# Bookkeeping of pending row-sum reductions in the background modulation generator (`ada_bg`, `ada_flush`)

A Trainium2 kernel in Tile, reviewed for correctness before it was run.

## The reference

~~~python
import jax
import jax.numpy as jnp
from jax import lax
import numpy as np
D_MODEL = 1024
BATCH = 1
SEQ = 256
DEPTH = 2
GRID_W = 64
CTX_LEN = 256
N_MIXERS = 3
CHUNK = 64
EPS = 1e-6
ALPHA = (2 * DEPTH) ** 0.25
BETA = (8 * DEPTH) ** -0.25
M_INNER = 2 * D_MODEL
M_HEADS = 4
M_DV = M_INNER // M_HEADS
M_DQK = M_DV // 2
M_CONV = 3
A_HEADS = 8
A_QLORA = 384
A_KVLORA = 256
A_DNOPE = 128
A_DROPE = 64
A_DV = 128
ROPE_BASE = 10000.0
Q_BLOCK = 128
G_HEADS = 4
G_DK = D_MODEL // (2 * G_HEADS)
G_DV = D_MODEL // G_HEADS
G_RANK = 16
G_TAU = 16.0
FFN_DIM = 2816
FFN_CONV = 3
kernel_name = "hybrid_mlstm_mla_gla_convffn_trunk"
def _count(kind):
    return len(range(kind, DEPTH, N_MIXERS))
def _layer_norm(x, g, b):
    xf = x.astype(jnp.float32)
    mu = jnp.mean(xf, -1, keepdims=True)
    var = jnp.mean(jnp.square(xf - mu), -1, keepdims=True)
    return ((xf - mu) * lax.rsqrt(var + EPS)).astype(x.dtype) * g + b
def _rms_norm(x, g):
    xf = x.astype(jnp.float32)
    return (xf * lax.rsqrt(jnp.mean(jnp.square(xf), -1, keepdims=True) + EPS)).astype(x.dtype) * g
def _head_rms_norm(x, g):
    B, T, H, d = x.shape
    return _rms_norm(x, g.reshape(H, d)).reshape(B, T, H * d)
def _dwconv(x, w, b):
    k = w.shape[0]
    y = lax.conv_general_dilated(x, w[:, None, :].astype(x.dtype), (1,), [(k // 2, k // 2)],
                                 dimension_numbers=("NWC", "WIO", "NWC"),
                                 feature_group_count=x.shape[-1])
    return y + b
def _modulation(cond, w, b):
    m = jax.nn.silu(cond) @ w + b
    return jnp.split(m[:, None, :], 6, axis=-1)
def _modulate(x, shift, scale):
    return x * (1 + scale) + shift
def _axial_angles(n_tokens):
    rows = n_tokens // GRID_W
    row = jnp.repeat(jnp.arange(rows, dtype=jnp.float32), GRID_W)
    col = jnp.tile(jnp.arange(GRID_W, dtype=jnp.float32), rows)
    n_freq = A_DROPE // 4
    inv_freq = ROPE_BASE ** (-jnp.arange(n_freq, dtype=jnp.float32) / n_freq)
    return row[:, None] * inv_freq, col[:, None] * inv_freq
def _rope_half(x, ang):
    x1, x2 = jnp.split(x, 2, axis=-1)
    cos = jnp.cos(ang).astype(x.dtype)
    sin = jnp.sin(ang).astype(x.dtype)
    return jnp.concatenate([x1 * cos - x2 * sin, x2 * cos + x1 * sin], -1)
def _axial_rope(x, ang_row, ang_col):
    xr, xc = jnp.split(x, 2, axis=-1)
    return jnp.concatenate([_rope_half(xr, ang_row), _rope_half(xc, ang_col)], -1)
def _time_flip(a, direction):
    return jnp.flip(a, axis=2) if direction == 1 else a
def _two_way(scan_fn, shared_c, gates_c, shared_l, gates_l, init):
    out_c, out_l = None, None
    for d in range(2):
        args_c = [_time_flip(a, d) for a in shared_c + tuple(g[d] for g in gates_c)]
        hc, state = scan_fn(*args_c, init)
        args_l = [_time_flip(a, d) for a in shared_l + tuple(g[d] for g in gates_l)]
        hl, _ = scan_fn(*args_l, state)
        hc, hl = _time_flip(hc, d), _time_flip(hl, d)
        out_c = hc if out_c is None else out_c + hc
        out_l = hl if out_l is None else out_l + hl
    return out_c, out_l
def _mlstm_chunk_scan(q, k, v, li, lf, state):
    B, H, T, _ = q.shape
    nc = T // CHUNK
    def chunks(a):
        a = a.astype(jnp.float32)
        return jnp.moveaxis(a.reshape(B, H, nc, CHUNK, *a.shape[3:]), 2, 0)
    tril = jnp.tril(jnp.ones((CHUNK, CHUNK), bool))
    def step(carry, inp):
        C, n, m = carry
        qc, kc, vc, ic, fc = inp
        b = jnp.cumsum(fc, axis=-1)
        dmat = jnp.where(tril, b[..., :, None] - b[..., None, :] + ic[..., None, :], -jnp.inf)
        inter = b + m[..., None]
        mj = jnp.maximum(inter, jnp.max(dmat, -1))
        wmat = jnp.exp(dmat - mj[..., None]) * jnp.einsum("bhjd,bhsd->bhjs", qc, kc)
        g = jnp.exp(inter - mj)
        num = g[..., None] * jnp.einsum("bhjd,bhde->bhje", qc, C) + jnp.einsum("bhjs,bhse->bhje", wmat, vc)
        den = g * jnp.einsum("bhjd,bhd->bhj", qc, n) + jnp.sum(wmat, -1)
        h = num / jnp.maximum(jnp.abs(den), jnp.exp(-mj))[..., None]
        bl = b[..., -1]
        ds = bl[..., None] - b + ic
        m_new = jnp.maximum(bl + m, jnp.max(ds, -1))
        kw = kc * jnp.exp(ds - m_new[..., None])[..., None]
        decay = jnp.exp(bl + m - m_new)
        C = decay[..., None, None] * C + jnp.einsum("bhsd,bhse->bhde", kw, vc)
        n = decay[..., None] * n + jnp.sum(kw, axis=2)
        return (C, n, m_new), h
    state, hs = lax.scan(step, state, tuple(chunks(a) for a in (q, k, v, li, lf)))
    return jnp.moveaxis(hs, 0, 2).reshape(B, H, T, -1), state
def _mlstm_inputs(h, w_up, conv_w, conv_b, w_qk, w_v, w_gates, b_gates):
    B, T, _ = h.shape
    x_m = h @ w_up
    x_c = jax.nn.silu(_dwconv(x_m, conv_w, conv_b))
    q, k = jnp.split(x_c @ w_qk, 2, axis=-1)
    q = q.reshape(B, T, M_HEADS, M_DQK).transpose(0, 2, 1, 3)
    k = k.reshape(B, T, M_HEADS, M_DQK).transpose(0, 2, 1, 3) * (M_DQK ** -0.5)
    v = (x_m @ w_v).reshape(B, T, M_HEADS, M_DV).transpose(0, 2, 1, 3)
    gates = jnp.einsum("bti,zig->zbgt", x_c, w_gates) + b_gates[:, None, :, None]
    li = gates[:, :, :M_HEADS].astype(jnp.float32)
    lf = jax.nn.log_sigmoid(gates[:, :, M_HEADS:].astype(jnp.float32))
    return (q, k, v), (li, lf)
def _mlstm_mixer(hl, hc, need_ctx, w_up, conv_w, conv_b, w_qk, w_v, w_gates, b_gates, w_og, norm_g, w_out):
    sh_l, gt_l = _mlstm_inputs(hl, w_up, conv_w, conv_b, w_qk, w_v, w_gates, b_gates)
    sh_c, gt_c = _mlstm_inputs(hc, w_up, conv_w, conv_b, w_qk, w_v, w_gates, b_gates)
    B = hl.shape[0]
    init = (jnp.zeros((B, M_HEADS, M_DQK, M_DV), jnp.float32),
            jnp.zeros((B, M_HEADS, M_DQK), jnp.float32),
            jnp.zeros((B, M_HEADS), jnp.float32))
    s_c, s_l = _two_way(_mlstm_chunk_scan, sh_c, gt_c, sh_l, gt_l, init)
    def out(h_in, s):
        Bq, T, _ = h_in.shape
        o = jax.nn.sigmoid(h_in @ w_og).reshape(Bq, T, M_HEADS, M_DV)
        hsum = o * s.transpose(0, 2, 1, 3).astype(h_in.dtype)
        return _head_rms_norm(hsum, norm_g) @ w_out
    return out(hl, s_l), (out(hc, s_c) if need_ctx else None)
def _mla_q(h, w_dq, q_norm, w_uq, ang):
    B, T, _ = h.shape
    q = (_rms_norm(h @ w_dq, q_norm) @ w_uq).reshape(B, T, A_HEADS, A_DNOPE + A_DROPE)
    if ang is None:
        return q
    q_nope, q_rope = jnp.split(q, [A_DNOPE], axis=-1)
    return jnp.concatenate([q_nope, _axial_rope(q_rope, ang[0][:, None], ang[1][:, None])], -1)
def _mla_kv(h, w_dkv, kv_norm, w_ukv, ang):
    B, T, _ = h.shape
    ckv, k_rope = jnp.split(h @ w_dkv, [A_KVLORA], axis=-1)
    if ang is not None:
        k_rope = _axial_rope(k_rope, ang[0], ang[1])
    kv = (_rms_norm(ckv, kv_norm) @ w_ukv).reshape(B, T, A_HEADS, A_DNOPE + A_DV)
    k_nope, v = jnp.split(kv, [A_DNOPE], axis=-1)
    k = jnp.concatenate([k_nope, jnp.broadcast_to(k_rope[:, :, None], (B, T, A_HEADS, A_DROPE))], -1)
    return k, v
def _attend(q, k, v):
    s = jnp.einsum("bqhd,bkhd->bhqk", q, k).astype(jnp.float32) * ((A_DNOPE + A_DROPE) ** -0.5)
    p = jax.nn.softmax(s, axis=-1).astype(v.dtype)
    return jnp.einsum("bhqk,bkhd->bqhd", p, v)
def _blocked_attend(q, k, v):
    B, T, H, d = q.shape
    qb = q.reshape(B, T // Q_BLOCK, Q_BLOCK, H, d).transpose(1, 0, 2, 3, 4)
    o = lax.map(lambda qi: _attend(qi, k, v), qb)
    return o.transpose(1, 0, 2, 3, 4).reshape(B, T, H, -1)
def _mla_mixer(hl, hc, need_ctx, ang, w_dq, q_norm, w_uq, w_dkv, kv_norm, w_ukv, w_out):
    B, T, _ = hl.shape
    kc, vc = _mla_kv(hc, w_dkv, kv_norm, w_ukv, None)
    kl, vl = _mla_kv(hl, w_dkv, kv_norm, w_ukv, ang)
    ql = _mla_q(hl, w_dq, q_norm, w_uq, ang)
    k_all = jnp.concatenate([kc, kl], axis=1)
    v_all = jnp.concatenate([vc, vl], axis=1)
    yl = _blocked_attend(ql, k_all, v_all).reshape(B, T, -1) @ w_out
    yc = None
    if need_ctx:
        qc = _mla_q(hc, w_dq, q_norm, w_uq, None)
        yc = _attend(qc, kc, vc).reshape(B, hc.shape[1], -1) @ w_out
    return yl, yc
def _gla_chunk_scan(q, k, v, la, S):
    B, H, T, _ = q.shape
    nc = T // CHUNK
    def chunks(a):
        a = a.astype(jnp.float32)
        return jnp.moveaxis(a.reshape(B, H, nc, CHUNK, *a.shape[3:]), 2, 0)
    tril = jnp.tril(jnp.ones((CHUNK, CHUNK), bool))
    def step(S, inp):
        qc, kc, vc, ac = inp
        b = jnp.cumsum(ac, axis=-2)
        inter = jnp.einsum("bhjd,bhde->bhje", qc * jnp.exp(b), S)
        rel = jnp.where(tril[:, :, None], b[:, :, :, None, :] - b[:, :, None, :, :], -jnp.inf)
        att = jnp.sum(qc[:, :, :, None, :] * kc[:, :, None, :, :] * jnp.exp(rel), axis=-1)
        o = inter + jnp.einsum("bhjs,bhse->bhje", att, vc)
        bl = b[:, :, -1:, :]
        S = jnp.exp(bl[:, :, 0, :, None]) * S + jnp.einsum("bhsd,bhse->bhde", kc * jnp.exp(bl - b), vc)
        return S, o
    S, os_ = lax.scan(step, S, tuple(chunks(a) for a in (q, k, v, la)))
    return jnp.moveaxis(os_, 0, 2).reshape(B, H, T, -1), S
def _gla_inputs(h, w_qk, w_v, w_a1, w_a2, b_a):
    B, T, _ = h.shape
    q, k = jnp.split(h @ w_qk, 2, axis=-1)
    q = q.reshape(B, T, G_HEADS, G_DK).transpose(0, 2, 1, 3) * (G_DK ** -0.5)
    k = k.reshape(B, T, G_HEADS, G_DK).transpose(0, 2, 1, 3)
    v = (h @ w_v).reshape(B, T, G_HEADS, G_DV).transpose(0, 2, 1, 3)
    z = jnp.einsum("zbtr,zrk->zbtk", jnp.einsum("btd,zdr->zbtr", h, w_a1), w_a2) + b_a[:, None, None, :]
    la = jax.nn.log_sigmoid(z.astype(jnp.float32)) / G_TAU
    la = la.reshape(2, B, T, G_HEADS, G_DK).transpose(0, 1, 3, 2, 4)
    return (q, k, v), (la,)
def _gla_mixer(hl, hc, need_ctx, w_qk, w_v, w_r, w_a1, w_a2, b_a, norm_g, w_out):
    sh_l, gt_l = _gla_inputs(hl, w_qk, w_v, w_a1, w_a2, b_a)
    sh_c, gt_c = _gla_inputs(hc, w_qk, w_v, w_a1, w_a2, b_a)
    init = jnp.zeros((hl.shape[0], G_HEADS, G_DK, G_DV), jnp.float32)
    s_c, s_l = _two_way(_gla_chunk_scan, sh_c, gt_c, sh_l, gt_l, init)
    def out(h_in, s):
        o = _head_rms_norm(s.transpose(0, 2, 1, 3).astype(h_in.dtype), norm_g)
        return (o * jax.nn.silu(h_in @ w_r)) @ w_out
    return out(hl, s_l), (out(hc, s_c) if need_ctx else None)
def _conv_ffn(h, w_in, conv_w, conv_b, w_out):
    gate, up = jnp.split(h @ w_in, 2, axis=-1)
    return (jax.nn.silu(_dwconv(gate, conv_w, conv_b)) * up) @ w_out
def setup_inputs(seed: int = 0) -> dict:
    key = jax.random.key(seed)
    keys = iter(jax.random.split(key, 48))
    D = D_MODEL
    nA, nB, nC = _count(0), _count(1), _count(2)
    def normal(shape):
        return jax.random.normal(next(keys), shape, jnp.float32)
    def dense(shape, fan_in, scale=1.0):
        return normal(shape) * (scale * fan_in ** -0.5)
    def gain(shape):
        return 1.0 + 0.05 * normal(shape)
    def bias(shape, s=0.02):
        return s * normal(shape)
    f_bias = jnp.asarray(np.linspace(3.0, 6.0, M_HEADS), jnp.float32)
    w_ukv = dense((nB, A_KVLORA, A_HEADS, A_DNOPE + A_DV), A_KVLORA)
    w_ukv = w_ukv.at[..., A_DNOPE:].multiply(BETA).reshape(nB, A_KVLORA, A_HEADS * (A_DNOPE + A_DV))
    return {
        "x": normal((BATCH, SEQ, D)),
        "c": normal((BATCH, D)),
        "ctx": normal((BATCH, CTX_LEN, D)),
        "c_ctx": normal((D,)),
        "ada_w": dense((DEPTH, D, 6 * D), D, 0.5),
        "ada_b": bias((DEPTH, 6 * D)),
        "ln_g": gain((DEPTH, 2, D)),
        "ln_b": bias((DEPTH, 2, D)),
        "ffn_w_in": dense((DEPTH, D, 2 * FFN_DIM), D, BETA),
        "ffn_conv_w": dense((DEPTH, FFN_CONV, FFN_DIM), FFN_CONV),
        "ffn_conv_b": bias((DEPTH, FFN_DIM)),
        "ffn_w_out": dense((DEPTH, FFN_DIM, D), FFN_DIM, BETA),
        "m_w_up": dense((nA, D, M_INNER), D),
        "m_conv_w": dense((nA, M_CONV, M_INNER), M_CONV),
        "m_conv_b": bias((nA, M_INNER)),
        "m_w_qk": dense((nA, M_INNER, 2 * M_HEADS * M_DQK), M_INNER),
        "m_w_v": dense((nA, M_INNER, M_HEADS * M_DV), M_INNER, BETA),
        "m_w_gates": dense((nA, 2, M_INNER, 2 * M_HEADS), M_INNER, 0.5),
        "m_b_gates": jnp.concatenate([0.1 * normal((nA, 2, M_HEADS)),
                                      f_bias + 0.1 * normal((nA, 2, M_HEADS))], axis=-1),
        "m_w_og": dense((nA, D, M_HEADS * M_DV), D),
        "m_norm_g": gain((nA, M_HEADS * M_DV)),
        "m_w_out": dense((nA, M_HEADS * M_DV, D), M_HEADS * M_DV, BETA),
        "a_w_dq": dense((nB, D, A_QLORA), D),
        "a_q_norm": gain((nB, A_QLORA)),
        "a_w_uq": dense((nB, A_QLORA, A_HEADS * (A_DNOPE + A_DROPE)), A_QLORA),
        "a_w_dkv": dense((nB, D, A_KVLORA + A_DROPE), D),
        "a_kv_norm": gain((nB, A_KVLORA)),
        "a_w_ukv": w_ukv,
        "a_w_out": dense((nB, A_HEADS * A_DV, D), A_HEADS * A_DV, BETA),
        "g_w_qk": dense((nC, D, 2 * G_HEADS * G_DK), D),
        "g_w_v": dense((nC, D, G_HEADS * G_DV), D, BETA),
        "g_w_r": dense((nC, D, G_HEADS * G_DV), D),
        "g_w_a1": dense((nC, 2, D, G_RANK), D),
        "g_w_a2": dense((nC, 2, G_RANK, G_HEADS * G_DK), G_RANK),
        "g_b_a": bias((nC, 2, G_HEADS * G_DK), 0.1),
        "g_norm_g": gain((nC, G_HEADS * G_DV)),
        "g_w_out": dense((nC, G_HEADS * G_DV, D), G_HEADS * G_DV, BETA),
    }
def reference(x, c, ctx, c_ctx, ada_w, ada_b, ln_g, ln_b,
              ffn_w_in, ffn_conv_w, ffn_conv_b, ffn_w_out,
              m_w_up, m_conv_w, m_conv_b, m_w_qk, m_w_v, m_w_gates, m_b_gates, m_w_og, m_norm_g, m_w_out,
              a_w_dq, a_q_norm, a_w_uq, a_w_dkv, a_kv_norm, a_w_ukv, a_w_out,
              g_w_qk, g_w_v, g_w_r, g_w_a1, g_w_a2, g_b_a, g_norm_g, g_w_out):
    ang = _axial_angles(x.shape[1])
    xc = ctx
    for i in range(DEPTH):
        need_ctx = i < DEPTH - 1
        kind, j = i % N_MIXERS, i // N_MIXERS
        ml = _modulation(c, ada_w[i], ada_b[i])
        mc = _modulation(c_ctx[None, :], ada_w[i], ada_b[i])
        hl = _modulate(x, ml[0], ml[1])
        hc = _modulate(xc, mc[0], mc[1])
        if kind == 0:
            yl, yc = _mlstm_mixer(hl, hc, need_ctx, m_w_up[j], m_conv_w[j], m_conv_b[j], m_w_qk[j], m_w_v[j],
                                  m_w_gates[j], m_b_gates[j], m_w_og[j], m_norm_g[j], m_w_out[j])
        elif kind == 1:
            yl, yc = _mla_mixer(hl, hc, need_ctx, ang, a_w_dq[j], a_q_norm[j], a_w_uq[j], a_w_dkv[j],
                                a_kv_norm[j], a_w_ukv[j], a_w_out[j])
        else:
            yl, yc = _gla_mixer(hl, hc, need_ctx, g_w_qk[j], g_w_v[j], g_w_r[j], g_w_a1[j], g_w_a2[j],
                                g_b_a[j], g_norm_g[j], g_w_out[j])
        x = _layer_norm(ALPHA * x + ml[2] * yl, ln_g[i, 0], ln_b[i, 0])
        f = _conv_ffn(_modulate(x, ml[3], ml[4]), ffn_w_in[i], ffn_conv_w[i], ffn_conv_b[i], ffn_w_out[i])
        x = _layer_norm(ALPHA * x + ml[5] * f, ln_g[i, 1], ln_b[i, 1])
        if need_ctx:
            xc = _layer_norm(ALPHA * xc + mc[2] * yc, ln_g[i, 0], ln_b[i, 0])
            fc = _conv_ffn(_modulate(xc, mc[3], mc[4]), ffn_w_in[i], ffn_conv_w[i], ffn_conv_b[i], ffn_w_out[i])
            xc = _layer_norm(ALPHA * xc + mc[5] * fc, ln_g[i, 1], ln_b[i, 1])
    return x
_drawn_inputs = setup_inputs
def setup_inputs(seed=0):
    import zlib
    import numpy as np
    out = dict(_drawn_inputs(seed))
    spreads = {}
    factors = {'ada_b': 4.315,
     'ffn_conv_b': 8.0,
     'm_conv_b': 7.301,
     'm_norm_g': 8.0,
     'a_w_dq': 8.0,
     'a_q_norm': 8.0,
     'a_w_uq': 8.0,
     'a_w_dkv': 4.931,
     'a_kv_norm': 8.0,
     'a_w_ukv': 3.536,
     'a_w_out': 4.612}
    for name, (base, spread) in spreads.items():
        noise = np.random.default_rng([zlib.crc32(name.encode()), seed]).standard_normal(out[name].shape)
        drawn = base * np.exp(spread * noise) if base else spread * noise
        out[name] = jnp.asarray(drawn.astype(out[name].dtype))
    for name, factor in factors.items():
        out[name] = (out[name] * factor).astype(out[name].dtype)
    return out
~~~

## The kernel before

This version passed the check below.

Parts that the change does not touch are left out, as marked.

~~~python
import numpy as np
from contextlib import ExitStack
import concourse.bass as bass
import concourse.tile as tile
from concourse import mybir
F32 = mybir.dt.float32
F32R = mybir.dt.float32r
I32 = mybir.dt.int32
AF = mybir.ActivationFunctionType
ALU = mybir.AluOpType
AX = mybir.AxisListType
D = 1024
SEQ = 256
CTX = 256
T = SEQ + CTX
DEPTH = 2
NSM0 = 32
GRID_W = 64
EPS = 1e-6
ALPHA = float((2 * DEPTH) ** 0.25)
F = 2816
NF = F // 128
H0 = 4
H1 = 8
DN, DR, DV = 128, 64, 128
ROPE_BASE = 10000.0
NEG = -1e30
CW = 1024
NB, NRAW, NU, NS = 3, 3, 31, 15
SUMS = 5
FILL = 6
FIRST = 2
XTRA = 4
QH = 6
HOLD = (5, 6, 8)
AHEAD = 8
PA, PB, PC = 0, 2, 4
VE = {1: (3, 0), 2: (3, 0), 3: (3, 0)}
ADA_U, ADA_T, ADA_Q, ADA_M, ADA_F = 1.4, 1.3, 1.6, 0.6, 1.25
NUP = 5
GATES = 11
WARM = 8
LOADS = (
    "a00 c a01 w0 x0 a10 a11 w1 x1 a20 a21 w2 x2 a30 a31 w3 x3 a40 a41 w4 x4 a50 a51 w5 x5 a60 a61 w6 x6 "
    "a70 a71 x7 w7 s u0 g0").split()
STEPS = (
# ... lines 47 to 50 left out
TAIL = {"mout": 4, "aout": 7, "fout1": 6}
WIDE = {"mout": 5, "aout": 7, "fout1": 10}
MWIDE = (3, 4, 5, 6)
YTAIL = 3
# ... lines 55 to 117 left out
def _pack(i):
# ... lines 119 to 130 left out
    for key, (n, cols) in ids.items():
# ... lines 132 to 162 left out
        ws[n, :, :cols] = b
    def col(a):
        a = np.asarray(a)
        k = a.shape[-1] // 128
# ... lines 167 to 172 left out
    parts = {
        "cond": np.stack([col(i["c"][0]), col(i["c_ctx"])], -1).reshape(128, 16),
        "ada_b": col(i["ada_b"][0, :2 * D]),
        "ln_g": col(i["ln_g"]), "ln_b": col(i["ln_b"]),
        "mcw": col(i["m_conv_w"][0]), "mcb": col(i["m_conv_b"][0]),
        "fcw0": col(i["ffn_conv_w"][0]), "fcb0": col(i["ffn_conv_b"][0]),
        "fcw1": col(i["ffn_conv_w"][1]), "fcb1": col(i["ffn_conv_b"][1]),
        "ada_c": col(i["ada_b"]),
        "mng": col(i["m_norm_g"][0]), "bg": bg,
        "qng": col(i["a_q_norm"][0]), "kvg": col(i["a_kv_norm"][0]),
    }
    off, o = {}, 0
# ... lines 185 to 190 left out
    cl = np.tile(np.arange(GRID_W, dtype=np.float32), rows)
# ... lines 192 to 197 left out
    rope = np.stack([np.tile(cc, (1, H1)), np.tile(ss, (1, H1))], 0).astype(np.float32)
# ... lines 199 to 219 left out
class Stream:
# ... lines 221 to 249 left out
    def _load(self):
# ... lines 251 to 255 left out
        t = k.pool.tile([128, CW], F32, tag=tag, name="raw", bufs=bufs)
# ... lines 257 to 274 left out
    def _split(self):
        k, j = self.k, self.ns
        key, wide = self.order[j]
        cols = self.ids[key][1]
        while self.nl <= j:
            self._load()
        self.nsum = max(self.nsum, j)
        while self.nsum < min(j + SUMS, self.n):
            while self.nl <= self.nsum:
                self._load()
            self._sum(self.nsum)
            self.nsum += 1
        raw = self.raw[j]
        if wide:
            h, l = self.unit(), None
            if self.later is None:
                l = self.unit()
        else:
            w = k.pool.tile([128, 2, CW], F32R, tag="w", name="w", bufs=NB)
            h, l = w[:, 0], w[:, 1]
            self.live.append(j)
        src = raw[:, :cols]
        self.cast = k.nc.scalar.copy(h[:, :cols], src)
        k.behind(self.cast, self.behind)
        if key[0] == "vt2":
            k.nc.scalar.dma_start(k.t2d[key[0][0], key[1], key[2]][:, :cols], src)
        self.hl[j] = [h, l]
        self.ns += 1
        if l is None:
            self.later.append((j, src, self.hl[j]))
        elif key[0] == "dkv" and key[2]:
            self.kept_low.append((j, src, h, l))
        else:
            self.low(j, src, h, l)
        while self._room():
            self._load()
    def release(self):
        self.k.tc.keep_in_program_order(self.low(*self.kept_low.pop(0)))
    def unit(self):
        return self.k.pool.tile([128, CW], F32R, tag="u", name="wu", bufs=NU)
    def low(self, j, src, h, l):
        n = src.shape[1]
        i = self.k.nc.vector.tensor_sub(l[:, :n], src, h[:, :n])
        self.k.behind(i, self.behind)
        self.made = i
        if self.order[j][0] == ("y21", 0, 1):
            self.second = i
        self.raw.pop(j)
        while self._room():
            self._load()
        return i
    def use(self, key, hold=False):
        i = self.nu
        assert self.order[i][0] == key, (self.order[i], key)
        self.live = [j for j in self.live if j >= i or j in self.kept]
        while self.ns < self.n and self.ns < min(i + AHEAD, self.limit) and (self.order[self.ns][1] or len(self.live) < NB):
            self._split()
        self.nu += 1
        if hold:
            self.kept.append(i)
        r = self.hl.pop(i)
        self.last = r[0]
        return r
    def pump(self, limit):
        self.limit = min(limit, self.n)
        while self.ns < self.limit and (self.order[self.ns][1] or len(self.live) < NB):
            self._split()
    def unhold(self, key=None):
        self.kept = [i for i in self.kept if key is not None and self.order[i][0][0] != key]
class K:
    def __init__(self, tc, es, off, a):
        self.tc, self.nc, self.off, self.a = tc, tc.nc, off, a
        self.pool = es.enter_context(tc.tile_pool(name="sb", bufs=1))
        self.psp = es.enter_context(tc.tile_pool(name="ps", bufs=8, space=bass.MemoryType.PSUM))
        self.dr = es.enter_context(tc.tile_pool(name="dr", bufs=1, space=bass.MemoryType.DRAM))
        self.bg, self.bg2, self.acc2, self.late = [], [], 0, []
    def u(self, name="u", dt=F32R):
        return self.pool.tile([128, 2, 512], dt, tag="u", name=name, bufs=NU)
    def uf(self, name="uf"):
        return self.pool.tile([128, 1024], F32, tag="u", name=name, bufs=NU)
    def s2(self, name="s2"):
        return self.pool.tile([128, 512], F32, tag="s2", name=name, bufs=NS)
    def hf(self, name="hf"):
        return self.pool.tile([128, 2, 256], F32R, tag="s2", name=name, bufs=NS)
    def ps(self, name="ps"):
        return self.psp.tile([128, 512], F32, tag="ps", name=name)
    def tiny(self, n, name):
        return self.pool.tile([128, n], F32, tag="tiny%d" % n, name=name, bufs=6 if n < 8 else 4 if n < 16 else 2)
    def mm3(self, out, w, x, start, stop, on=False, fixed=False):
        mm = self.nc.tensor.matmul
        q = mm(out, w[0], x[0], start=start, stop=False, skip_group_check=on)
        if fixed:
            self.tc.keep_in_program_order(q)
        mm(out, w[0], x[1], start=False, stop=False, skip_group_check=on)
        mm(out, w[1], x[0], start=False, stop=stop, skip_group_check=on)
    def behind(self, i, others):
        for o in others:
            if o.ins.engine == i.ins.engine:
                self.tc.add_manual_dep(i.ins, o.ins.name, mybir.DependencyInfo(
                    mybir.DependencyClass.NoSync, mybir.DependencyReason.DATA), reason="behind")
    def split(self, hi, lo, src):
        self.nc.scalar.copy(hi, src)
        self.nc.vector.tensor_sub(lo, src, hi)
    def smc(self, name):
        o, n = self.off[name]
        return self.sm0[:, o:o + n] if o < NSM0 else self.sm[:, o - NSM0:o - NSM0 + n]
    def step(self, q):
        if q:
            try:
                next(q[0])
            except StopIteration:
                q.pop(0)
    def tick(self, n=1, n2=0):
        for _ in range(n):
            self.step(self.bg)
        self.acc2 += n2
        while self.acc2 >= 1:
            self.step(self.bg2)
            self.acc2 -= 1
    def take_late(self):
        self.bg, self.late = self.bg + self.late, []
    def drain(self):
        while self.bg:
            self.step(self.bg)
    def setup(self):
        nc, p = self.nc, self.pool
        a = self.a
        self.sm = p.tile([128, a["sm"].shape[1]], F32, name="sm")
        self.sm0 = p.tile([128, NSM0], F32, name="sm0")
        jp = p.tile([128, 128], I32, tag="s2", name="jp", bufs=NS)
        nc.gpsimd.iota(jp, pattern=[[1, 128]], base=0, channel_multiplier=-1)
        self.jp = jp
        self.ident = p.tile([128, 128], F32, name="ident")
        self.mask = p.tile([128, 2, 128], F32, name="mask")
        self.k1 = p.tile([128, 1], F32, name="k1")
        nc.vector.memset(self.k1, 1.0)
        self.zero = p.tile([128, 512], F32R, tag="s2", name="zero", bufs=NS)
        nc.vector.memset(self.zero.bitcast(F32), 0.0)
        self.keps = p.tile([128, 1], F32, name="keps")
        nc.vector.memset(self.keps, EPS)
        self.cond = p.tile([128, 8, 32], F32, tag="s2", name="cond", bufs=NS)
        nc.gpsimd.memset(self.cond, 0.0)
        self.mod0 = p.tile([128, 2, 8, 2], F32, name="mod0")
        self.modc = {(0, c): self.mod0[:, c] for c in range(2)}
        self.gd = {}
        self.adav = p.tile([128, 32], F32, name="adav")
        nc.vector.memset(self.adav, 0.0)
        for l in range(2):
            for c in (3, 4) if l == 0 else (0, 1, 3, 4):
                self.modc[l, c] = p.tile([128, 8, 2], F32, name="mod%d%d" % (l, c))
            for c in (2, 5):
                self.gd[l, c] = self.dr.tile([2, D], F32, name="gd%d%d" % (l, c))
    def ada_mm(self, pr, ws):
        for x, w in ws:
            for j in range(4):
                q = slice(32 * j, 32 * j + 32)
                self.nc.tensor.matmul(pr[q, 0:256], self.cond[:, 4 * x + j, :], w[:, j * 256:(j + 1) * 256],
                                      start=x == 0, stop=x == 1, tile_position=(0, 32 * j), skip_group_check=True)
    def ada_copy(self, pr):
        r = self.pool.tile([128, 256], F32, tag="s2", name="adarow", bufs=NS)
        self.nc.scalar.copy(r, pr[:, 0:256])
        return r
    def ada_T(self, pr, r):
        for c in range(2):
            self.nc.tensor.transpose(pr[:, 256 + 128 * c:384 + 128 * c], r[:, c * 128:(c + 1) * 128], self.ident)
    def ada_cols(self, f, pr):
        nc = self.nc
        b = self.smc("ada_b").rearrange("p (c f) -> p c f", c=2)[:, :, f:f + 1].to_broadcast([128, 2, 2])
        p = pr[:, 256:512].rearrange("p (c j i) -> p c i j", c=2, i=32)[:, :, 0:2]
        t = self.tiny(4, "adt").rearrange("p (c b) -> p c b", c=2)
        nc.vector.tensor_reduce(t, p, axis=AX.X, op=ALU.add)
        nc.vector.tensor_tensor(self.mod0[:, :, f, :], t, b, op=ALU.add)
    def ada_bg(self, l, c, k0, k1, nconds):
        nc = self.nc
        if c in (2, 5):
            v = self.adav
            col = v[:, 0:8 * nconds].rearrange("p (j k) -> p k j", k=8)
        else:
            col = self.modc[l, c][:, :, 0:nconds]
        for k in range(k0, k1):
            for j in range(nconds):
                self.ada_flush(2)
                if j == 0:
                    w = self.art.pop(0)
                if self.nst % 2:
                    o = w
                else:
                    o = self.pool.tile([128, 1024], F32, tag="junk", name="junk", bufs=1)
                    self.gate(o[0:1, 0:1])
                nc.gpsimd.tensor_tensor(o, w, self.bc[j], op=ALU.mult)
                self.nst += 1
                free = j == nconds - 1
                if free and o is not w:
                    self.nfree += 1
                    free = False
                self.pend.append((o, col[:, k, j:j + 1], free, None))
                yield
        while any(x[1] is not None for x in self.pend):
            self.ada_flush(0)
            yield
        b = self.smc("ada_c")[:, 48 * l + 8 * c + k0:48 * l + 8 * c + k1].unsqueeze(2).to_broadcast([128, k1 - k0, nconds])
        col = col[:, k0:k1]
        nc.vector.scalar_tensor_tensor(col, col, 1.0 if c in (1, 4) else 0.0, b, op0=ALU.add, op1=ALU.add)
        if c in (2, 5):
            t = self.pool.tile([128, 32], F32, tag="adat", name="adat", bufs=1)
            nc.vector.transpose(t, v)
            for q in range(4):
                nc.sync.dma_start(self.gd[l, c].rearrange("j (k q i) -> q (j k) i", q=4, i=32)[q, 0:8 * nconds],
                                  t[32 * q:32 * q + 8 * nconds])
    def ada_flush(self, keep):
        while len(self.pend) > keep - 1 and self.pend:
            o, col, free, _ = self.pend.pop(0)
            self.nc.scalar.activation(o, o, AF.Identity, accum_out=col)
            self.nfree += free
            if keep == 0:
                break
        while self.nfree:
            self.nfree -= 1
            self.ar_load()
    def gate(self, ap):
        self.nc.scalar.copy(ap, self.st.last[0:1, 0:1].bitcast(F32))
    def ar_load(self):
        if self.arq:
            l, c, k = self.arq.pop(0)
            w = self.pool.tile([128, 1024], F32, tag=("ar", "ar", "ar1")[self.nar % 3], name="ar", bufs=(2, 2, 1)[self.nar % 3])
            self.nar += 1
            self.nc.sync.dma_start(w, self.a["adaT"][l, c, k])
            self.art.append(w)
    def ada_all(self, items):
        nc = self.nc
        self.bc = []
        for j in range(2):
            r = self.pool.tile([128, 1024], F32, tag="acc", name="bc", bufs=2)
            self.gate(r[0:1, 0:1])
            nc.sync.dma_start(r, self.a["crow"][j:j + 1, :].to_broadcast([128, 1024]))
            self.bc.append(r)
        self.arq = [(l, c, k) for l, c, k0, k1 in items for k in range(k0, k1)]
        self.art, self.nar = [], 0
        self.pend, self.nst, self.nfree = [], 0, 0
        for _ in range(3):
            self.ar_load()
        for _ in range(2):
            yield
        for r in self.bc:
            nc.scalar.activation(r, r, AF.Silu)
        yield
        for l, c, k0, k1 in items:
            yield from self.ada_bg(l, c, k0, k1, 2 if l == 0 or c < 2 else 1)
        self.bc = None
    def mod_tile(self, k):
        nc = self.nc
        sh, sc = self.modc[0, 0], self.modc[0, 1]
        x = self.xT[k]
        for g in range(2):
            c = 1 - g
            v = x[:, g * 256:(g + 1) * 256]
            if g == 0:
                nc.vector.tensor_scalar(v, v, sc[:, k, c:c + 1], sh[:, k, c:c + 1], op0=ALU.mult, op1=ALU.add)
            else:
                nc.scalar.activation(v, v, AF.Identity, bias=sh[:, k, c:c + 1], scale=sc[:, k, c:c + 1])
    def start_up(self):
        nc, st = self.nc, self.st
        self.hT = []
        self.xcd = self.dr.tile([16, 128, 512], F32, name="xcd")
        self.xmd = self.dr.tile([16, 128, 512], F32, name="xmd")
        self.t2d = {("v", p, j): self.dr.tile([128, 1024], F32, name="t2d") for p in range(2) for j in range(4)}
        self.t4d = [self.dr.tile([128, 1024], F32, name="t4d") for _ in range(6)]
        self.t4q = [(n, j) for n in ("y11", "yt1", "yt3", "yt4") for j in range(6)]
        self.xA, self.x1, self.xc, self.xcr, self.gx = {}, {}, [], [], []
        raw, tag = {}, [("raw", NRAW)] * 3 + [("ar", 2)] * 2 + [("ar1", 1), ("junk", 1), ("u", NU)]
        nw = NUP * 128
        for step in LOADS:
            op, n = step[0], [int(x) for x in step[1:]]
            if op == "a":
                t = raw[step] = self.uf("adaw")
                src = self.a["ada0"][2 * n[0] + n[1]]
            elif op == "x":
                t = raw[step] = self.s2("xT")
                src = self.a["tokT"][n[0]]
            elif op == "w":
                t = raw[step] = self.pool.tile([128, CW], F32, tag=tag[n[0]][0], name="raw0", bufs=tag[n[0]][1])
                c = slice(0, nw if n[0] < 2 else 512)
                t, src = t[:, c], self.a["up0"][n[0]][:, c]
            elif op == "u":
                t = raw[step] = self.pool.tile([128, CW], F32, tag="raw", name="up4", bufs=NRAW)
                t, src = t[:, :768], self.a["up4"]
            elif op == "c":
                t, src = self.sm0, self.a["sm0"]
            elif op == "g":
                t = self.gw = self.pool.tile([128, 16, 32], F32, tag="s2", name="gw", bufs=NS)
                src = self.a["gw"]
            else:
                t, src = self.sm, self.a["sm"]
            i = nc.sync.dma_start(t, src)
            if step not in ("u0", "g0"):
                self.tc.keep_in_program_order(i)
        self.xT = [raw["x%d" % k] for k in range(8)]
        w3 = [self.pool.tile([128, 2, CW], F32R, tag="w", name="w", bufs=NB) for _ in range(3)]
        w = {k: (t[:, 0], t[:, 1]) for k, t in zip((3, 4, 5), w3)}
        w[0] = [self.pool.tile([128, CW], F32R, tag="acc", name="w0", bufs=2) for _ in range(2)]
        self.tc.keep_in_program_order(nc.scalar.activation(self.tiny(1, "pre"), self.keps, AF.Silu))
        e = mybir.EngineType
        idle = self.ps("idle")
        rows, adas, hT = {}, {}, {}
        ps, made = {}, [0] * NUP
        with self.tc.manual_schedule(engines={e.PE, e.DVE, e.Activation}):
            for _ in range(WARM):
                nc.tensor.matmul(idle, self.zero[:, 0:128], self.zero, start=True, stop=True)
            for step in STEPS:
                op, n = step[0], [int(x) for x in step[1:]]
                g = n[0]
                if op == "Q":
                    nc.scalar.activation(self.cond[:, :, 0:2], self.smc("cond").rearrange("p (a b) -> p a b", b=2),
                                         AF.Silu)
                    nc.vector.tensor_scalar(self.ident, self.jp, 0.0, None, op0=ALU.is_equal)
                    b1 = self.smc("ada_b")[:, 8:16]
                    nc.vector.tensor_scalar(b1, b1, 1.0, None, op0=ALU.add)
                elif op == "M":
                    nc.vector.tensor_scalar(self.mask[:, 0], self.jp, 0.0, NEG, op0=ALU.is_gt, op1=ALU.mult)
                    nc.vector.tensor_scalar(self.mask[:, 1], self.jp, 0.0, NEG, op0=ALU.is_lt, op1=ALU.mult)
                    self.jp = None
                elif op == "I":
                    for _ in range(g):
                        nc.tensor.matmul(idle, self.zero[:, 0:128], self.zero, start=True, stop=True)
                elif op in "Aab":
                    if g not in rows:
                        rows[g] = self.ps("adar")
                    self.ada_mm(rows[g], [(x, raw["a%d%d" % (g, x)]) for x in {"A": (0, 1), "a": (0,), "b": (1,)}[op]])
                elif op == "C":
                    adas[g] = self.ada_copy(rows[g])
                elif op == "T":
                    self.ada_T(rows[g], adas[g])
                elif op == "O":
                    self.ada_cols(g, rows[g])
                elif op == "E":
                    self.mod_tile(g)
                elif op == "H":
                    h = hT[g] = self.u("hT")
                    self.split(h[:, 0, :], h[:, 1, :], self.xT[g])
                elif op == "e":
                    h = hT[g] = self.u("hT")
                    x, (c, l) = self.xT[g], (slice(0, 256), slice(256, 512))
                    sh, sc = self.modc[0, 0][:, g], self.modc[0, 1][:, g]
                    nc.vector.tensor_scalar(x[:, c], x[:, c], sc[:, 1:2], sh[:, 1:2], op0=ALU.mult, op1=ALU.add)
                    nc.scalar.activation(h[:, 0, l], x[:, l], AF.Identity, bias=sh[:, 0:1], scale=sc[:, 0:1])
                    nc.vector.tensor_copy(h[:, 0, c], x[:, c])
                elif op == "l":
                    nc.vector.tensor_scalar(x[:, l], x[:, l], sc[:, 0:1], sh[:, 0:1], op0=ALU.mult, op1=ALU.add)
                    nc.vector.tensor_sub(h[:, 1], x, h[:, 0])
                elif op in "WwvyzKkU":
                    if op == "U":
                        g = "u"
                        raw["wu"] = raw["u0"]
                    if g not in w:
                        w[g] = [self.pool.tile([128, CW], F32R, tag="u", name="w0", bufs=NU) for _ in range(2)]
                    c = slice(256, nw) if op in "yz" else slice(0, 256 if op in "wv" else 768 if op == "U" else nw if g < 2 else 512)
                    hi, lo, src = w[g][0][:, c], w[g][1][:, c], raw["w%s" % g][:, c]
                    if op == "w":
                        nc.vector.tensor_copy(hi, src)
                    elif op in "WyKU":
                        nc.scalar.copy(hi, src)
                    if op in "WvzkU":
                        nc.vector.tensor_sub(lo, src, hi)
                else:
                    k, m = n
                    if m not in ps:
                        ps[m] = self.ps("up")
                    wk, o = (w["u"], k - 2) if m == 4 and k > 1 else (w[k], m)
                    c = slice(o * 128, (o + 1) * 128)
                    for i, j in {"V": ((0, 0), (0, 1), (1, 0)), "P": ((0, 0),), "L": ((1, 0),), "R": ((0, 1),)}[op]:
                        nc.tensor.matmul(ps[m], wk[i][:, c], hT[k][:, j], start=made[m] == 0, stop=made[m] == 23)
                        made[m] += 1
        self.hT = [hT[k] for k in range(8)]
        raw = adas = w = w3 = rows = x = h = wk = hi = lo = src = t = None
        for m in range(NUP):
            self.up_evac(m, ps[m])
    def conv(self, ps, w3, b, tmp, n):
        nc = self.nc
        nseg = n // 256
        nc.scalar.activation(tmp[:, :n], ps[:, :n], AF.Identity, bias=b, scale=w3[1])
        t3 = tmp[:, :n].rearrange("p (s t) -> p s t", s=nseg)
        p3 = ps[:, :n].rearrange("p (s t) -> p s t", s=nseg)
        nc.vector.scalar_tensor_tensor(t3[:, :, 1:256], p3[:, :, 0:255], w3[0], t3[:, :, 1:256],
                                       op0=ALU.mult, op1=ALU.add)
        nc.vector.scalar_tensor_tensor(t3[:, :, 0:255], p3[:, :, 1:256], w3[2], t3[:, :, 0:255],
                                       op0=ALU.mult, op1=ALU.add)
        nc.scalar.activation(tmp[:, :n], tmp[:, :n], AF.Silu)
# ... lines 662 to 681 left out
    def gate_mm(self, q):
        if q == 0:
            self.gp = self.ps("gates")
        for j in range(4):
            r = slice(32 * j, 32 * j + 32)
            self.nc.tensor.matmul(self.gp[r], self.gw[:, 4 * q + j, :], self.gx.pop(0), start=q == 0, stop=q == 3,
                                  tile_position=(0, 32 * j), skip_group_check=True)
    def w_up(self):
# ... lines 690 to 703 left out
    def xc_load(self, k):
# ... lines 705 to 709 left out
        if len(self.xcr) > 3 or k >= 16:
            x = self.xcr.pop(0)
            u = self.u("xc")
            pin(self.nc.scalar.copy(u[:, 0], x))
            self.nc.vector.tensor_sub(u[:, 1], x, u[:, 0])
            self.xc.append(u)
    def tokmm(self, key, s, x, evac, each=None):
# ... lines 717 to 719 left out
        for c in range(nk // 2):
# ... lines 721 to 728 left out
            self.tick(1, ADA_T)
            if each is not None:
                each(s, c)
        for t in range(4):
            evac(s, t, pss[t])
    def w_og(self):
        self.od = self.dr.tile([H0, 4, 128, 512], F32, name="od")
# ... lines 736 to 749 left out
    def x_sums(self):
# ... lines 751 to 760 left out
        for j in range(8):
            x1, x2 = r.pop(j)
            nc.vector.tensor_sub(x2[:, b], x1[:, b], x2[:, b])
            nc.vector.tensor_sub(x1[:, b], x1[:, a], x1[:, b])
# ... lines 765 to 771 left out
            self.xA["S2", j], self.xA["S3", j] = u[:, :, a], u[:, :, b]
            u = self.x1.pop(j)
            self.split(u[:, 0, b], u[:, 1, b], x2[:, b])
            self.xA["S1", j] = u[:, :, b]
# ... lines 776 to 781 left out
    def w_v(self):
        nc, st, A = self.nc, self.st, self.xA
        self.vd = self.dr.tile([H0, 4, 128, 512], F32, name="vd")
# ... lines 785 to 834 left out
    def gate_sum(self):
        nc = self.nc
        sel = self.pool.tile([128, 128], F32R, tag="s2", name="sel", bufs=NS)
# ... lines 838 to 853 left out
        R = slice(0, 64)
# ... lines 855 to 858 left out
    def gate_chain(self):
        nc = self.nc
        zi, zf, ab = self.zi, self.zf, self.s2("ab")
        R = slice(0, 64)
# ... lines 863 to 883 left out
        self.ad = self.dr.tile([2, 4, 512], F32, name="ad")
# ... lines 885 to 894 left out
        self.gcol = self.pool.tile([128, 2, 4, 64], F32, tag="s2", name="gcol", bufs=NS)
        nc.vector.tensor_copy(self.gcol.rearrange("p a b c -> p (a b c)"), pt)
        yield
    def w_qk(self, h, nt, early=None):
        self.qk = getattr(self, "qk", {})
        for j in range(4):
            m = (h * 2 + j) if j < 2 else (8 + h * 2 + j - 2)
            ps = self.ps("qk")
            for c in range(2):
                if early is not None and (j, c) == VE[h]:
                    early()
                w = self.st.use(("qk", m, c))
# ... lines 907 to 914 left out
    def s_mm(self, h):
        nc = self.nc
        q = [self.qk.pop((h, 0)), self.qk.pop((h, 1))]
        kk = [self.qk.pop((h, 2)), self.qk.pop((h, 3))]
        pc = self.ps("sc")
        for jb in range(2):
# ... lines 921 to 931 left out
        S = []
# ... lines 933 to 937 left out
    def head(self, h, S, big=False):
# ... lines 939 to 951 left out
        P = []
        for g in range(3):
            jbs = [0, 1] if g == 0 else [g + 1]
            if big:
                w = self.uf("W")
                W = [w[:, 0:512], w[:, 512:1024]]
            else:
                W = [self.s2("W0"), self.s2("W1")]
# ... lines 960 to 989 left out
            R = self.tiny(4, "R")
# ... lines 991 to 1008 left out
        for grp in ([(t, s) for s in range(2) for t in (0, 1)], [(t, s) for s in range(2) for t in (2, 3)],
# ... lines 1010 to 1012 left out
            for n, (t, s) in sorted(enumerate(grp), key=lambda x: -x[1][0] * (x[1][0] > 1)):
                src, b0 = P[t]
                q = nc.tensor.transpose(pt[:, n * 128:(n + 1) * 128], src[:, b0 + s * 128:b0 + (s + 1) * 128], self.ident)
                if lead is None:
                    lead = q
                elif t > 1:
# ... lines 1019 to 1107 left out
    def ln_rows(self, pss, xres, gate, fin=None):
        nc = self.nc
        self.zs = zs = []
        for t in range(2):
# ... lines 1112 to 1127 left out
            fine = len(pss[1]) > 2
            if fin is not None:
                g, b, out = fin
                for c0, c1 in ((0, 512), (512, 1024)):
# ... lines 1132 to 1151 left out
    def ln_mod_cols(self, ln, l, c, cond):
        nc = self.nc
        A = self.tiny(8, "lnA")
        B = self.tiny(8, "lnB")
# ... lines 1156 to 1163 left out
    def ln_T(self, zs, A, B, dst, tail, both=True, between={}):
        nc = self.nc
        lone = both and tail
        for k0 in (0, 2, 6) if lone else range(0, 8, 2 if both else 4):
# ... lines 1168 to 1173 left out
            for k in sorted(range(k0, k0 + n), key=lambda k: k % 2 * lone):
                for t in (1, 0) if both and not lone else (0, 1):
                    q = nc.tensor.transpose(at(k)[:, t * 128:(t + 1) * 128], zs[t][:, k * 128:(k + 1) * 128], self.ident)
                    if lead is None:
                        lead = q
                    elif both and not lone:
# ... lines 1180 to 1215 left out
    def aout_fin(self, o1, pl, xr, gate, fi, h1u, att):
# ... lines 1217 to 1241 left out
        A, B = self.ln_mod_cols(2, 1, 3, 0)
# ... lines 1243 to 1272 left out
        def lows(n):
            for _ in range(n):
                j, src, w = low.pop(0)
                w[1] = st.unit()
                i = pin(st.low(j, src, w[0], w[1]))
# ... lines 1278 to 1411 left out
    def res_load(self, src, t0, base=None):
        xs = []
        for t in range(2):
            hs = []
            for h in range(2):
                x = self.s2("xres")
                c = slice(h * 512, (h + 1) * 512)
                if base is not None:
                    self.nc.gpsimd.dma_start(x, base[:, c].to_broadcast([128, 512]))
                    self.nc.gpsimd.dma_start(x, src[t0 + t][:, c], accum_op=ALU.add)
# ... lines 1422 to 1426 left out
    def ffn_first(self, pre, hT):
        mm, gs, q = self.nc.tensor.matmul, slice(256, 512), None
        for k in range(FIRST):
            h, c = hT(k), slice(k * 128, (k + 1) * 128)
            for terms in (((0, 0), (1, 0)), ((0, 1),)):
                for w, ps in pre:
                    for i, j in terms:
                        p = mm(ps[:, gs], w[i][:, c], h[j][:, gs], start=k == i == j == 0, stop=False)
                        if q is not None:
                            self.behind(p, [q])
                        q = p
# ... lines 1438 to 1451 left out
    def ffn_in(self, l, hT, n, nt, pre=(), both=None):
# ... lines 1453 to 1457 left out
        for p in range(NF):
            pss = []
            for j in range(2):
                if both is not None:
                    if pre:
                        ps = pre.pop(0)
                    else:
                        w = st.use((key, p, j))
# ... lines 1466 to 1471 left out
                elif pre:
                    if len(pre) == NB:
                        self.ffn_first(pre, hT)
                    w, ps = pre.pop(0)
                    self.ffn_half(ps, w, hT, 1, FIRST)
                    if not pre:
# ... lines 1478 to 1489 left out
            if l == 0:
                if p % 2:
                    self.act_sums(p // 2, acts.pop(), tmp)
                else:
                    acts.append(tmp)
# ... lines 1495 to 1500 left out
    def t4_step(self, n):
        for _ in range(n):
            name, j = self.t4q.pop(0)
            n, cols = self.st.ids[name, 0, j]
            d, src = self.t4d[j], self.st.ws[n]
# ... lines 1506 to 1512 left out
    def act_sums(self, j, x1, x2):
# ... lines 1514 to 1517 left out
        d = self.dr.tile([128, 768], F32, name="fd")
# ... lines 1519 to 1532 left out
    def w_fout0(self, x1d, mid):
# ... lines 1534 to 1538 left out
        def operand():
            if parts:
                x, i = parts.pop(0)
                r = self.s2("zr")
                js = [j for j in (2 * i, 2 * i + 1) if j < 11]
# ... lines 1544 to 1546 left out
            if len(got) > 2 or not parts and got:
                x, js, r = got.pop(0)
                n = 256 * len(js)
                u = self.u("fz")
# ... lines 1551 to 1569 left out
        for i in range(6):
            for name, ps, x in (("yt2", p6, "S2"), ("y11", p1, "1"), ("yt3", p7, "S3"), ("yt1", p5, "S1")):
# ... lines 1572 to 1578 left out
                for f in ("S2", "1", "S3", "S1"):
                    if f == x:
                        for j in (2 * i, 2 * i + 1):
                            A.pop((f, j), None)
                self.tick(1)
                if n >= 8:
# ... lines 1585 to 1750 left out
    def ukn(self, g, heads=range(H1), held=None):
        cs = slice(g * 256, (g + 1) * 256)
        for h in heads:
# ... lines 1754 to 1761 left out
            if h % 2:
                lows = []
                for j in range(2):
                    hi, lo, src = self.kn[h - 1 + j][:, 0, cs], self.kn[h - 1 + j][:, 1, cs], ps[:, j * 256:(j + 1) * 256]
                    i = self.nc.scalar.copy(hi, src)
                    if held is not None:
                        self.tc.keep_in_program_order(i)
                    lows.append(lambda lo=lo, src=src, hi=hi: self.nc.vector.tensor_sub(lo, src, hi))
                if held is not None:
                    held += lows
                else:
# ... lines 1773 to 1791 left out
    def rope_load(self):
        self.ropet = []
        for t in range(2):
            r = self.pool.tile([128, 2, 512], F32, tag="ar", name="rope", bufs=2)
# ... lines 1796 to 1803 left out
    def mla(self, hl):
# ... lines 1805 to 1863 left out
        for t in range(2):
            r = self.s2("qr")
            self.rope_rows(r, pss[t], t, 512)
            u = self.pool.tile([128, H1, 2, 64], F32R, tag="u", name="qrs", bufs=NU)
# ... lines 1868 to 1889 left out
        def rotary(i):
# ... lines 1891 to 1895 left out
            u = self.pool.tile([128, 512], F32R, tag="s2", name="qrT", bufs=NS)
# ... lines 1897 to 1899 left out
        def scores(h):
            Ps = []
            for t in range(2):
# ... lines 1903 to 1911 left out
                P = self.s2("P1")
# ... lines 1913 to 1918 left out
        def trans(h, Ps):
            PT = []
# ... lines 1921 to 1953 left out
        for h in range(H1 + 1):
            if h == 2:
                st.pump(ao + 4)
            if h >= 2:
                PTs[h - 2] = trans(h - 2, Ps.pop(h - 2))
            if h in HOLD:
                hi, lo = cut
# ... lines 1961 to 1972 left out
            if h >= 2:
                attend(h - 2, PTs.pop(h - 2), h == H1)
        PT = trans(H1 - 1, Ps.pop(H1 - 1))
        yield oT
# ... lines 1977 to 1980 left out
def build(tc, off, a, out):
    es = ExitStack()
    with es:
# ... lines 1984 to 1992 left out
        k.w_og()
        while k.bg2:
            k.step(k.bg2)
        k.w_v()
        k.drain()
        k.bg2.append(k.ada_all([(0, 3, 4, 8)] + [(l, c, 0, 8) for l, c in ((0, 4), (0, 5), (1, 0), (1, 1), (1, 2), (1, 3), (1, 4), (1, 5))]))
        S = None
        tt = None
        k.hn = {}
        for h in range(H0):
# ... lines 2003 to 2014 left out
            S = k.s_mm(h)
# ... lines 2016 to 2032 left out
        x1d = k.dr.tile([4, 128, D], F32, name="x1d")
        gb = {}
        h0 = [k.u("h0") for _ in range(8)]
        def after0(pss, xr, gate, g, ln, l, c, dst, xdst):
            cond = 1 - g
            A, B = k.ln_mod_cols(ln, l, c, cond)
            yield from k.ln_rows(pss, xr, gate)
            zs = k.zs
            yield from k.ln_T(zs, A, B, dst, g == 1)
            if xdst is not None:
                k.late.append(k.ln_x(ln, zs, xdst))
        k.bg = [after0(pc, xr, gate, 0, 0, 0, 3, lambda i: (h0[i][:, 0, 0:256], h0[i][:, 1, 0:256]),
# ... lines 2045 to 2060 left out
        k.drain()
        while k.bg2:
            k.step(k.bg2)
        h0 = None
# ... lines 2065 to 2067 left out
        x2d = k.dr.tile([2, 128, D], F32, name="x2d")
# ... lines 2069 to 2071 left out
        def mid(g, zs, stats, first=None):
            if g is None:
                st.limit = kv0 + PA
                k.rope_load()
# ... lines 2076 to 2078 left out
        def norm1(g, zs, stats, first):
            A, B = k.ln_mod_cols(1, 1, 0, 1 - g)
            if first is not None:
                first()
                hlu.extend([k.u("hl") for _ in range(4)])
# ... lines 2084 to 2118 left out
        x3d = k.dr.tile([2, 128, D], F32, name="x3d")
# ... lines 2120 to 2137 left out
def kernel(**inputs):
# ... lines 2139 to 2144 left out
    for n, v in arrays.items():
        feeds["in_" + n] = v
        aps[n] = nc.dram_tensor("in_" + n, v.shape, mybir.dt.from_np(v.dtype), kind="ExternalInput").ap()
    out = nc.dram_tensor("out_0_dram", (SEQ, D), F32, kind="ExternalOutput").ap()
# ... lines 2149 to 2153 left out
~~~

## The change

The background job that computes the remaining modulation vectors multiplies weight tiles by a broadcast condition row on GpSimd. It queues each product for a ScalarE accumulate that yields one column. The change trims the queue's records to the three fields in use: the product tile, the destination column and the flag that frees a load slot. The drain at the end of each vector then runs for as long as the queue holds anything.

~~~diff
--- before.py
+++ after.py
@@ -466,11 +466,11 @@
                 free = j == nconds - 1
                 if free and o is not w:
                     self.nfree += 1
                     free = False
-                self.pend.append((o, col[:, k, j:j + 1], free, None))
+                self.pend.append((o, col[:, k, j:j + 1], free))
                 yield
-        while any(x[1] is not None for x in self.pend):
+        while self.pend:
             self.ada_flush(0)
             yield
         b = self.smc("ada_c")[:, 48 * l + 8 * c + k0:48 * l + 8 * c + k1].unsqueeze(2).to_broadcast([128, k1 - k0, nconds])
         col = col[:, k0:k1]
@@ -482,9 +482,9 @@
                 nc.sync.dma_start(self.gd[l, c].rearrange("j (k q i) -> q (j k) i", q=4, i=32)[q, 0:8 * nconds],
                                   t[32 * q:32 * q + 8 * nconds])
     def ada_flush(self, keep):
         while len(self.pend) > keep - 1 and self.pend:
-            o, col, free, _ = self.pend.pop(0)
+            o, col, free = self.pend.pop(0)
             self.nc.scalar.activation(o, o, AF.Identity, accum_out=col)
             self.nfree += free
             if keep == 0:
                 break
~~~

## The check

The check is the build for the chip, then a run in the instruction-level simulator with its race detector on. The run must end, and the outputs must be finite and agree with the reference within bounds. The ways it can end:

A. it passes
B. a data race: two accesses to the same memory (SBUF, PSUM or DRAM) that nothing orders, a PSUM bank conflict among them
C. a semaphore race: a wait that different increments can meet, or an increment or clear that is not ordered with a wait and can change what the wait sees
D. deadlock or hang: instructions wait on each other for ever, whether the build finds the cycle, the simulator stops, or the run times out
E. NaN or inf turns up in an output or on the way
F. wrong values: finite, but they differ from the reference by more than the check allows
G. a read of memory that was never written or still holds another tile's data, or an access out of bounds
H. the build refuses the kernel: no space, an operand or instruction that the hardware rules do not allow, or a check of the builder such as low-precision accumulation
I. the chip stops the program with an error

## The review, before the run

**Record shape.** This is the only place where the edit could break the build. `self.pend` is emptied in `ada_all` (`self.pend, self.nst, self.nfree = [], 0, 0`). It is filled by one append in `ada_bg`, now `(o, col[:, k, j:j + 1], free)`. It is unpacked once in `ada_flush`, now `o, col, free = self.pend.pop(0)`. Both ends moved to three fields together. A second append with four fields in a left-out line would raise an unpack error during the build. No shown line outside these three functions names `pend`, and the left-out parts are stated to be untouched.

**Drain condition.** The old test was `any(x[1] is not None for x in self.pend)`. Field 1 is always the slice `col[:, k, j:j + 1]`, never `None`, so the test was true exactly when the list was non-empty. `while self.pend` is the same predicate on a Python list and compares no access pattern.

**Trip count of the drain.** Inside the loop, `ada_flush(2)` pops while `len(self.pend) > 1`, leaving at most one record, and the append makes two. Every vector traced has at least eight appends, so the drain starts with two records.
- `ada_flush(0)` has `keep - 1 = -1`, so the loop enters, pops one record and breaks on `keep == 0`.
- Two passes give two activations and two yields, then the list is empty.
- The old loop did the same: two, one, none.

The yield count matters because `tick` and `step` interleave this generator with the main stream. It has not changed, so the emission order has not changed either.

**Termination.** Each drain pass removes one record and nothing appends during it, so the Python loop cannot spin.

**Result complete before use.** The bias add `scalar_tensor_tensor(col, col, ...)` reads all columns only after the drain. Every `accum_out=col` instruction has been emitted by then, and Tile orders the ScalarE writes before the VectorE read. For `c in (2, 5)` the transpose of `adav` follows on VectorE. The columns that `nconds` leaves unused were first written by `nc.vector.memset(self.adav, 0.0)`.

**Weight and junk slots.** With `nconds = 2`, even `nst` writes `junk` (one buffer) and odd `nst` works in place in `w`. The record then carries `free=True`, and `ar_load` follows that record's activation. With `nconds = 1`, the junk case adds to `nfree` at once and stores `free=False`. The edit touches neither rule. Loads on tags `ar`, `ar`, `ar1` therefore keep their order, three in flight over 2 + 1 slots. Reuse of `junk` is ordered by the tile's own accesses: gate copy, GpSimd multiply, ScalarE accumulate, next gate copy.

**Tile lifetime.** The file drops references deliberately, for example `raw = adas = w = ... = None`. The dropped generator expression kept none after `any` returned. The dropped `_` held only `None`. The locals `o`, `col` and `w` live as long as before.

**Engines and memory.** No instruction, operand, dtype, shape or dependency changes. GpSimd still works only on SBUF tiles, as the Trainium skill's PSUM page requires. No PSUM bank is touched in these functions. Semaphores come from Tile and follow the same instruction list. Numerics are the same instructions on the same data.

**Least trusted place.** The three-way unpack in `ada_flush` rests on there being no other producer. The initialisation, single append and single pop form a closed set in the code shown. The emitted program should match the version that passed.

A 0.97, B 0.004, C 0.002, D 0.005, E 0.002, F 0.004, G 0.003, H 0.009, I 0.001.

Forecast: A

## The result

The version passed the check.

## An earlier try

An earlier version of this change deadlocked:

~~~text
DeadlockException: Deadlock detected!
Tile raw_7796 (needed by I-7797, InstDMACopy from kernel.py::263) is waiting for a slot of tag 'ar1' of pool 'sb' (bufs=1); all of that tag's slots are held by ar_7692.
Tile lnA_10282 (needed by I-10284, InstTensorTensor from kernel.py::1160) is waiting for a slot of tag 'tiny8' of pool 'sb' (bufs=4); all of that tag's slots are held by lnA_8742, lnA_9004, lnB_8743, lnB_9005.
Tile ar_7914 (needed by I-7915, InstDMACopy from kernel.py::501) is waiting for a slot of tag 'ar' (without tag= or offset=, a tile's tag is its name) of pool 'sb' (bufs=2); all of that tag's slots are held by ar_7868, raw_7800.
Tile junk_7833 (needed by I-7834, InstTensorCopy from kernel.py::495) is waiting for a slot of tag 'junk' (without tag= or offset=, a tile's tag is its name) of pool 'sb' (bufs=1); all of that tag's slots are held by raw_7798.
Tile raw_7886 (needed by I-7887, InstDMACopy from kernel.py::263) is waiting for a slot of tag 'raw' (without tag= or offset=, a tile's tag is its name) of pool 'sb' (bufs=3); all of that tag's slots are held by raw_7700, raw_7733, raw_7788.
[cut]
~~~

From that version to this one:

~~~diff
--- before.py
+++ after.py
@@ -30,19 +30,19 @@
 SUMS = 5
 FILL = 6
 FIRST = 2
 XTRA = 4
 QH = 6
 HOLD = (5, 6, 8)
 AHEAD = 8
 PA, PB, PC = 0, 2, 4
 VE = {1: (3, 0), 2: (3, 0), 3: (3, 0)}
-ADA_U, ADA_T, ADA_Q, ADA_M, ADA_F = 1.4, 1.3, 1.5, 1.0, 1.25
+ADA_U, ADA_T, ADA_Q, ADA_M, ADA_F = 1.4, 1.3, 1.6, 0.6, 1.25
 NUP = 5
 GATES = 11
 WARM = 8
 LOADS = (
     "a00 c a01 w0 x0 a10 a11 w1 x1 a20 a21 w2 x2 a30 a31 w3 x3 a40 a41 w4 x4 a50 a51 w5 x5 a60 a61 w6 x6 "
     "a70 a71 x7 w7 s u0 g0").split()
 STEPS = (
     "Q0 a0 I2 b0 C0 w0 I1 T0 O0 y0 e0 I5 P00 P01 P02 P03 l0 P04 R00 A1 z0 C1 R01 L02 R02 v0 T1 O1 L00 L01 W1 "
     "L03 R03 L04 R04 E1 H1 I1 A2 C2 V10 T2 O2 W2 V11 V12 V13 E2 H2 A3 C3 V20 T3 O3 W3 V21 V22 E3 V23 A4 H3 C4 "
~~~

## Which parts matter

Each of these was run through the same check:

- the change without its part at lines 470 to 472 (from `self.pend.append((o, col[:, k, j:j + 1], free, None))`) of the kernel before: was refused by the build ("ValueError: too many values to unpack (expected 3) /   line 384, in step: next(q[0]) /   line 522, in ada_all: yield from self.ada_bg(l, c, k0, k1, 2 if l == 0 or c < 2 else 1)")
- the change without its part at lines 486 to 486 (from `o, col, free, _ = self.pend.pop(0)`) of the kernel before: was refused by the build ("ValueError: not enough values to unpack (expected 4, got 3) /   line 384, in step: next(q[0]) /   line 522, in ada_all: yield from self.ada_bg(l, c, k0, k1, 2 if l == 0 or c < 2 else 1)")

## Why

**The record and its two ends.** `self.pend` is set to an empty list in `ada_all`. It is filled by `self.pend.append((o, col[:, k, j:j + 1], free))` and unpacked by `o, col, free = self.pend.pop(0)`. Both ends must have the same width, and the runs with a part left out decide this. Keeping the four-field append against the three-name unpack was refused with "too many values to unpack (expected 3)". Keeping the four-name unpack against the three-field append was refused with "not enough values to unpack (expected 4, got 3)". A mismatch fails while the kernel is being built, so it cannot reach the chip as wrong values.

**The drain condition.** The old test asked whether any record's field 1 was not `None`. That field is always `col[:, k, j:j + 1]`, so the test was true exactly when the list held something. `while self.pend` asks the same. No run isolates this line: the first partial run reverts it together with the append.

**The number of yields.** `ada_flush(2)` pops while `len(self.pend) > 1`, and one append follows. The length at the appends therefore goes 1, 2, 2, and so on, and a vector of eight or more appends ends with two records. Each `ada_flush(0)` pops one and leaves at `if keep == 0`. That makes two activations and two yields, before and after the change. A drain that emptied the queue in one pass would give one yield fewer per vector and move every later background step. Whether that alone would fail was not run.

**Why the pacing matters.** The earlier try differs from this version only in `ADA_Q` and `ADA_M`: 1.5 and 1.0 there, 1.6 and 0.6 here. It held the same record edit and deadlocked. The record edit alone is thus not what deadlocked, and this version's constants are those of the kernel before. The old records with 1.5 and 1.0 were not run. `tick` turns such a rate into background steps through `self.acc2 += n2`, as `self.tick(1, ADA_T)` shows. The uses of `ADA_Q` and `ADA_M` are in left-out lines; presumably they too set where `ada_bg` code is emitted between the weight loads.

The message shows what the order has to protect. Its numbers appear to rise in tracing order, as `raw_7796` with I-7797 suggests.
- `ar_7692` comes first in code. `raw_7796` comes later and waits for its `ar1` slot.
- `raw_7798` comes before `junk_7833`, which waits for the `junk` slot that `raw_7798` holds.
- `ar_7868` and `raw_7800` come before `ar_7914`, which waits for an `ar` slot.

The stream's weight tiles and the background's tiles thus take turns in the same small tags. A background `ar` tile is released only after the GpSimd multiplies that read it, and after its ScalarE accumulate too when a product is made in place. A multiply into `junk` first needs the gate copy into that tile.

**What is not settled.** The list is cut, and the link from the holders back to the waiters is not printed, so the exact cycle is inference. It is also not shown which of the two constants mattered. The emitted programs before and after were not compared instruction by instruction.

**Values.** The bias add on `col` follows the drain, so every `accum_out=col` has been emitted by then and Tile orders the write before the read. Leaving the drain early by one record would have put that add ahead of the last accumulate. This was not run.

## On a chip

Read from the code, the edit changes only Python records and an equivalent loop test, so it should bring no chip question that the kernel before did not have. Nothing shown ran either version on a chip, so that rests on the code alone.

## The review in hindsight

The forecast was right. Two steps decided it: the closed set of one initialisation, one append and one pop, and the drain count ("Two passes give two activations and two yields, then the list is empty"). The review also named the unpack as the least trusted place and predicted an unpack error during the build for a mismatch. Both partial runs ended that way.

One argument was thinner than it sounded: "Reuse of `junk` is ordered by the tile's own accesses". Its paragraph treated `junk`, `ar` and `ar1` as private to the background job. `start_up` already shows the same tags given to `raw0` tiles, and `rope_load` uses `ar`. The earlier try shows stream `raw` tiles holding `ar` and `junk` slots. Whether these slots deadlock appears to depend on the emission order across both users, which the unchanged yield count and unchanged `ADA_*` rates preserve. The review did state that the yield count matters, so the conclusion stands.

## What to carry to other kernels

When a queued record changes its width, find every append and every unpack and change them together; a mismatch here was refused by the build on each side. When a generator is stepped at a rate, count its yields before and after the edit, because the order of emission can decide whether the slots deadlock. In this kernel, changing only two pacing constants separated a deadlock from a pass, so check which other code shares the tags before calling a slot order safe.
